# A change to a kernel

A Trainium2 kernel in raw Bass. Each change is traced through the code before it is run; then its result is given, and at the end why.

## The inputs

From the reference program:

~~~python
D_MODEL = 1024
BATCH = 1
SEQ = 2048
DEPTH = 2
CTX_LEN = 256
GRID_W = 64
N_MIXERS = 2
HGRN_HEADS = 8
HGRN_HEAD_DIM = D_MODEL // HGRN_HEADS
HGRN_WIDTH = HGRN_HEADS * HGRN_HEAD_DIM
CHUNK = 64
POOL_WINDOWS = (2, 4, 8, 16)
POOL_WIDTH = D_MODEL
POOL_GROUPS = len(POOL_WINDOWS)
POOL_GROUP_DIM = POOL_WIDTH // POOL_GROUPS
N_HGRN_LAYERS = (DEPTH + 1) // 2
N_POOL_LAYERS = DEPTH // 2
EPS = 1e-6
kernel_name = 'hybrid_hgrn2_pool_prefix_dit'
_drawn_inputs = setup_inputs
def setup_inputs(seed: int = 0) -> dict:
    key = jax.random.key(seed)
    ks = jax.random.split(key, 18)
    d, e, g = D_MODEL, HGRN_WIDTH, POOL_GROUP_DIM
    n = jax.random.normal
    return {
        'x': n(ks[0], (BATCH, SEQ, d), jnp.float32),
        'c': n(ks[1], (BATCH, d), jnp.float32),
        'ctx': n(ks[2], (BATCH, CTX_LEN, d), jnp.float32),
        'c_ctx': n(ks[3], (d,), jnp.float32),
        'ada_w': n(ks[4], (DEPTH, d, 3 * d), jnp.float32) * (0.5 * d ** -0.5),
        'ada_b': n(ks[5], (DEPTH, 3 * d), jnp.float32) * 0.02,
        'norm_w': 1.0 + 0.05 * n(ks[6], (DEPTH, d), jnp.float32),
        'hgrn_w_in': n(ks[7], (N_HGRN_LAYERS, d, 5 * e), jnp.float32) * d ** -0.5,
        'hgrn_lb_logits': 0.1 * n(ks[8], (N_HGRN_LAYERS, 2, e), jnp.float32),
        'hgrn_gnorm_w': 1.0 + 0.05 * n(ks[9], (N_HGRN_LAYERS, e), jnp.float32),
        'hgrn_w_out': n(ks[10], (N_HGRN_LAYERS, e, d), jnp.float32) * e ** -0.5,
        'pool_w_in': n(ks[11], (N_POOL_LAYERS, d, 2 * POOL_WIDTH), jnp.float32) * d ** -0.5,
        'pool_w_grp': n(ks[12], (N_POOL_LAYERS, POOL_GROUPS, g, g), jnp.float32) * g ** -0.5,
        'pool_scale': 1.0 + 0.05 * n(ks[13], (N_POOL_LAYERS, POOL_WIDTH), jnp.float32),
        'pool_w_out': n(ks[14], (N_POOL_LAYERS, POOL_WIDTH, d), jnp.float32) * POOL_WIDTH ** -0.5,
        'final_norm_w': 1.0 + 0.05 * n(ks[15], (d,), jnp.float32),
    }
def setup_inputs(seed=0):
    import zlib
    import numpy as np
    out = dict(_drawn_inputs(seed))
    spreads = {}
    factors = {'ctx': 8.0,
     'c_ctx': 8.0,
     'norm_w': 3.191,
     'hgrn_lb_logits': 8.0,
     'hgrn_gnorm_w': 5.732,
     'pool_scale': 6.186}
    for name, (base, spread) in spreads.items():
        noise = np.random.default_rng([zlib.crc32(name.encode()), seed]).standard_normal(out[name].shape)
        drawn = base * np.exp(spread * noise) if base else spread * noise
        out[name] = __import__('jax').numpy.asarray(drawn.astype(out[name].dtype))
    for name, factor in factors.items():
        out[name] = (out[name] * factor).astype(out[name].dtype)
    return out
~~~

## The kernel

This version passes the check below. Parts that the changes do not touch are left out, as marked.

~~~python
import concourse.bass as bass
from concourse import mybir
from contextlib import ExitStack
FP32 = mybir.dt.float32
FP32R = mybir.dt.float32r
BF16 = mybir.dt.bfloat16
U8 = mybir.dt.uint8
ALU = mybir.AluOpType
ACT = mybir.ActivationFunctionType
P = 128
D = 1024
KT = D // P
SEQ = 2048
CTX = 256
NCOL = CTX + SEQ
BLK = 512
NBLK = SEQ // BLK
HEADS = 8
CHUNK = 64
GRID_W = 64
# ... lines 21 to 24 left out
GROUPS = ([("v", "c")] + [("v", b) for b in range(NBLK)] + [("q", b) for b in range(NBLK)]
# ... lines 26 to 28 left out
NG = len(GROUPS)
SLICES = ["v", "q", "f", "b", "z"]
# ... lines 31 to 57 left out
def hybrid_kernel(nc, x, ctx, ada_w, ada_late, vecs, w_in, w_out, pool_w_in, pool_w_grp, pool_w_out,
# ... lines 59 to 64 left out
    with es:
        base0 = (nc.sbuf_base + 31) // 32 * 32
        top = nc.sbuf_usable_end
        cursor = [base0]
        def place(name, shape, dt):
            size = 4
            if dt == BF16:
                size = 2
            if dt == U8:
                size = 1
            n = size
            for s in shape[1:]:
                n *= s
            t = nc.alloc_sbuf_tensor_at(name, shape, dt, offset=cursor[0])
            cursor[0] += (n + 31) // 32 * 32
            assert cursor[0] <= top, (name, cursor[0], top)
            return t
        def sem(name):
            return es.enter_context(nc.semaphore(name))
        bank = [es.enter_context(nc.psum_tensor(f"bank{i}", [P, BLK], FP32)) for i in range(8)]
        PJ0, PJ1, TB, AB, U0, U1, OB, MB = range(8)
        MROW = (U0, OB, MB, PJ1)
# ... lines 87 to 100 left out
        held = cursor[0]
# ... lines 102 to 130 left out
        cursor[0] = late_at
        grow = place("grow", [4 * KT, P], FP32)
        cursor[0] = kp_at
        v_t = place("v_t", [P, BLK], FP32)
        cursor[0] = start_at
        xt0 = place("xt0", [P, 8, D], FP32)
        junk0 = place("junk0", [P, D], BF16)
        hf0_at = cursor[0]
        hf0 = place("hf0", [P, 2, BLK], FP32)
# ... lines 140 to 144 left out
        assert cursor[0] <= start_end
        cursor[0] = hf0_at
        maskf = place("maskf", [P, 2, P], FP32)
        cursor[0] = held
        ada_sb = place("ada_sb", [P, KT, 2, D], FP32)
        ada_hi = place("ada_hi", [P, 4, D], FP32R)
        ada_lo = place("ada_lo", [P, 4, D], FP32R)
# ... lines 152 to 159 stand in the diff
        wo_lo0 = place("wo_lo0", [P, KT, D], BF16)
        gateb = place("gateb", [P, D], FP32)
        og_bf = place("og_bf", [P, 2, KT, P], BF16)
        xn = place("xn", [P, 2, D], FP32)
        hf1_at = cursor[0]
        hf1 = place("hf1", [P, 2, KT, P], FP32)
        og = place("og", [P, 2, KT, P], FP32)
        og_hi = place("og_hi", [P, 2, KT, P], FP32R)
        og_lo = place("og_lo", [P, 2, KT, P], FP32R)
        xr = place("xr", [P, 3, D], FP32)
        cursor[0] = held
        wo_raw0 = place("wo_raw0", [P, KT, NCOL], FP32)[:, :, CTX + 2 * BLK:CTX + 4 * BLK]
        cursor[0] = hf1_at
        fwb = place("fwb", [P, D], FP32)
# ... lines 174 to 179 stand in the diff
        wo_raw1a = place("wo_raw1a", [P, 4, D], FP32)
        wo_hi, wo_lo = (wo_hi0, wo_hi1), (wo_lo0, wo_lo1)
        def wo_raw(layer, k):
            if layer == 0:
                return wo_raw0[:, k, :]
            return wo_raw1a[:, k, :] if k < 4 else wo_raw1b[:, k - 4, :]
        def slot0(n):
            return hf1_at + (n + 1) * 2 * D * 4
        cursor[0] = w_at
        py = place("py", [P, 2, 2, NBLK, BLK], FP32)
        pw_lo_b = place("pw_lo_b", [P, 6, 4, P], FP32R)
        pw_bf_b = place("pw_bf_b", [P, 6, 4, P], BF16)
        inv = place("inv", [P, 4, GRID_W], FP32)
        cursor[0] = w_at + 13 * D * 4
        pw_bf_a = place("pw_bf_a", [P, 2, 4, P], BF16)
        pw_hi_b = place("pw_hi_b", [P, 6, 4, P], FP32R)
        wgrp = place("wgrp", [P, 2, 2, 2 * P], FP32)
        assert cursor[0] <= slot0(0)
        cursor[0] = slot0(0)
        pw_raw = place("pw_raw", [P, 2, 4, P], FP32)
        pxa = place("pxa", [P, 2, BLK], FP32)
        assert cursor[0] == slot0(1)
        pw_hi_a = place("pw_hi_a", [P, 2, 4, P], FP32R)
        pxb = place("pxb", [P, 2, BLK], FP32)
        assert cursor[0] == slot0(2)
        pw_lo_a = place("pw_lo_a", [P, 2, 4, P], FP32R)
        upad = place("upad", [P, 2, 8, 80], FP32)
        dd = place("dd", [P, 2, 8, 80], FP32)
        def pw(which, m):
            a, b = {"hi": (pw_hi_a, pw_hi_b), "lo": (pw_lo_a, pw_lo_b), "bf": (pw_bf_a, pw_bf_b)}[which]
            return a[:, m, :, :] if m < 2 else b[:, m - 2, :, :]
        s = {}
        for n in """const_in vec_in set_pe set_act set_dve mod_done ahi_ready alo_ready mrow_act mrow_dve tr_done
# ... lines 213 to 217 left out
                    h1_ready pw_cut pw_part pl_chain p_ready y_mm y_read pclamped pln1p psg_ready gy_ready inv_in
                    fw_in zero_done fin_act head_vec c1_chain xn0 gy_mul0 h1_hi_ready cv_ready qp_ready h_mod""".split():
            s[n] = sem(n)
        for n, slots in (("ada_in", KT), ("x_in", 8), ("raw_in", 2), ("og_out", NBLK), ("ot_in", 2), ("xr_in", 3),
                         ("x1_out", 3), ("praw_in", 2), ("wgrp_in", 2), ("gy_out", 2 * NBLK), ("wo_in", 4), ("out_done", 3)):
# ... lines 223 to 229 left out
        def heads(e, body):
            for h in range(HEADS):
                body(h, h == 0, h == HEADS - 1)
        NT0 = NCOL // P
        NTL = SEQ // P
        GT0 = [(0, 2)] + [(2 + 4 * b, 4) for b in range(NBLK)]
        def load_x0(sp, t):
            if t >= 8:
                g = next(i for i, (a, n) in enumerate(GT0) if a <= t - 8 < a + n)
# ... lines 239 to 244 stand in the diff
            if i == 0:
                e.wait_ge(s["obf0_ready"], layer + 1)
            else:
                e.wait_ge(s["obf_ready"], (NTL - 1) * layer + i)
        def load_gated(sp, layer, i):
            n, t = NTL * layer + i, tile_of(i)
            if i >= 2:
                sp.wait_ge(s["olo_ready"], n - 1)
                bf_ready(sp, layer, i - 2)
            if i % 4 == 0:
                b = t // 4
                if layer == 0:
                    sp.wait_ge(s[f"og_out{b}"], 16 * HEADS)
                else:
                    for par in range(2):
                        sp.wait_ge(s[f"gy_out{NBLK * par + b}"], 16 * 2 * 2)
            src = (gt_d, gy_d)[layer]
            sp.dma_start(og[:, i % 2, :, :],
# ... lines 263 to 268 stand in the diff
                sp.dma_start(gy_d[row:row + P, b * BLK:(b + 1) * BLK],
                             py[:, g % 2, n // NBLK, b, :]).then_inc(s[f"gy_out{NBLK * (g % 2) + b}"], 16)
                if g == 3 and n == NBLK + 1:
                    sp.wait_ge(s["pw_cut"], 32)
                    load_gated(sp, 1, 0)
                    t = tile_of(0)
                    sp.wait_ge(s["p_ready"], 33)
                    sp.dma_start(xr[:, 0, :], x1_d[t * P:(t + 1) * P, :]).then_inc(s["xr_in0"], 16)
        def store_out(sp, i):
            sp.wait_ge(s["fin_act"], i + 1)
            t = tile_of(i)
            sp.dma_start(out[t * P:(t + 1) * P, :], xr[:, i % 3, :]).then_inc(s[f"out_done{i % 3}"], 16)
        def ppool_free(act, g, n):
            act.wait_ge(s["p_ready"], 1 + g * 8 + max(n - 1, 0))
        def gy_free(act, g, n):
            if n >= 2:
                act.wait_ge(s["gy_ready"], g * 8 + n - 1)
        rms_n = [0]
        def rms(act, src, junk, row, t):
# ... lines 288 to 290 left out
            act.activation(rstd[:, row, t:t + 1], ssq[:, row, t:t + 1], ACT.Ln, scale=1.0 / D,
                           bias=eps[:, 0:1]).then_inc(s["nrm_act"], 1)
# ... lines 293 to 300 left out
        def modulate_first(act, g):
            w = GT0[g][1] * P
            for k in range(KT):
# ... lines 304 to 308 left out
                act.activation(hf0[:, n % 2, 0:w], bank[(AB, U1)[n % 2]][:, 0:w], ACT.Identity,
                               scale=gmul[:, row, k:k + 1], bias=gadd[:, row, k:k + 1]).then_inc(s["h_mod"], 1)
# ... lines 311 to 313 left out
        def _(sp):
# ... lines 315 to 346 left out
            sp.wait_ge(s["proj_done"], (HEADS - 1) * NG + 21)
            for j in range(4):
                sp.dma_start(wo_raw0[:, 2 * j:2 * j + 2, :],
                             w_out[2 * j * P:2 * (j + 1) * P, :].rearrange("(k p) n -> p k n", p=P)
                             ).then_inc(s[f"wo_in{j}"], 16)
            sp.wait_ge(s["x_done"], NX * HEADS)
            load_gated(sp, 0, 0)
            sp.wait_ge(s["o_done"], NA * HEADS)
            sp.wait_ge(s["og_mul"], NBLK * HEADS)
# ... lines 356 to 358 left out
            for i in range(NTL):
# ... lines 360 to 362 left out
                if i >= 3:
                    sp.wait_ge(s[f"x1_out{i % 3}"], 16 * (i // 3))
                    sp.wait_ge(s["xn_ready"], i - 2)
                sp.dma_start(xr[:, i % 3, :], x[t * P:(t + 1) * P, :]).then_inc(s[f"xr_in{i % 3}"], 16)
            pw_v = pool_w_in.rearrange("(k p) n -> p k n", p=P)
            def load_slices(g, ms):
                for m in ms:
                    n = 8 * g + m
                    if n >= 2:
                        sp.wait_ge(s["pw_cut"], n - 1)
                    sl, half = m // 2, m % 2
# ... lines 374 to 376 left out
            sp.wait_ge(s["y_done"], NTL - 1)
            load_slices(0, range(2))
            sp.wait_ge(s["h1_ready"], 2 * NTL)
            for i in range(3):
                sp.wait_ge(s[f"x1_out{i}"], 16 * len(range(i, NTL, 3)))
            sp.dma_start(inv[:, :, :], inv_in.rearrange("(a g) w -> a g w", a=1).to_broadcast([P, 4, GRID_W])
                         ).then_inc(s["inv_in"], 16)
            for g in range(4):
                if g >= 2:
                    sp.wait_ge(s["y_mm"], 2 * NBLK * (g - 1))
                sp.dma_start(wgrp[:, g % 2, :, :],
                             pool_w_grp[g, :, :].rearrange("(k p) n -> p k n", p=P)).then_inc(s[f"wgrp_in{g % 2}"], 16)
                load_slices(g, range(2 if g == 0 else 0, 8))
                if g >= 1:
                    store_gy(sp, g - 1)
            for b in range(NBLK):
                sp.wait_ge(s[f"gy_out{b}"], 16 * 2 * 2)
            w_out_v = pool_w_out.rearrange("(k p) n -> p k n", p=P)
            for j in range(2):
# ... lines 396 to 404 stand in the diff
            sp.wait_ge(s["gy_ready"], 32)
            for i in range(NTL):
                if i + 1 < NTL:
                    load_gated(sp, 1, i + 1)
                t = tile_of(i)
# ... lines 410 to 414 left out
            store_out(sp, NTL - 1)
            for i in range(3):
                sp.wait_ge(s[f"out_done{i}"], 16 * len(range(i, NTL, 3)))
        @block.gpsimd
        def _(pool):
            pool.wait_ge(s["c1_chain"], 2)
            def cut_half(h, m):
# ... lines 422 to 433 left out
                pool.tensor_tensor(w_lo[:, b, :, :], raw, w_hi[:, b, :, :].bitcast(FP32),
                                   ALU.subtract).then_inc(s["w_cut"], 1)
            for m in range(3):
                cut_half(0, m)
            def head(h, first, last):
                for st in range(NG):
# ... lines 440 to 455 left out
                    for dh, m in CUTS.get(st, []):
                        if not (dh and last):
                            cut_half(h + dh, m)
            heads(pool, head)
            def round_gated(layer):
                for i in range(1, NTL):
                    n = NTL * layer + i
                    pool.wait_ge(s[f"ot_in{i % 2}"], 16 * (n // 2 + 1))
                    if i >= 2:
                        pool.wait_ge(s["y_done"], n - 1)
                    if n == 1:
                        pool.wait_ge(s["og_ready"], NBLK * HEADS)
                    pool.tensor_copy(og_bf[:, i % 2, :, :], og[:, i % 2, :, :]).then_inc(s["obf_ready"], 1)
            round_gated(0)
            for n in range(32):
# ... lines 471 to 481 stand in the diff
                pool.tensor_copy(pw("hi", m), raw).then_inc(s["pw_part"], 1)
                pool.tensor_copy(pw("bf", m), raw).then_inc(s["pw_part"], 1)
                pool.wait_ge(s["pw_part"], 2 * n + 1)
                pool.tensor_tensor(pw("lo", m), raw, pw("hi", m).bitcast(FP32),
                                   ALU.subtract).then_inc(s["pw_cut"], 1)
# ... lines 487 to 489 left out
        def _(act):
# ... lines 491 to 497 left out
            step(act.activation(sil[:, 0, :], vcol[:, R_C:R_C + 16], ACT.Exp, scale=-1.0))
            for n in range(2 * KT):
# ... lines 500 to 502 left out
                act.activation(ada_hi[:, n % 4, :], ada_sb[:, n // 2, n % 2, :], ACT.Copy).then_inc(s["ahi_ready"], 1)
# ... lines 504 to 514 left out
            def head(h, first, last):
                for st in range(NG):
# ... lines 517 to 521 left out
                    pj = bank[PJ0 + st % 2]
                    if kind == "v":
                        need(act, "v_tr", NV, h, st)
                        act.activation(v_t[:, 0:w], pj[:, 0:w], ACT.Copy).then_inc(s["proj_read"], 1)
                    else:
# ... lines 527 to 530 left out
                        if kind in "qz":
                            act.activation(xb[:, p, 0:w], pj[:, 0:w], ACT.Copy).then_inc(s["proj_read"], 1)
                        else:
                            ex.then_inc(s["proj_read"], 1)
                    fi = st - 1 - F0
                    if 0 <= fi < NF:
# ... lines 537 to 542 left out
                        act.activation(em[:, 0:n], mid, ACT.Exp).then_inc(s["small"], 1)
                        need(act, "centred", NF, h, fi + 1)
                        need(act, "small", NF, h, fi + 1)
                        act.activation(xa[:, p, 0:n * CHUNK], xb[:, p, 0:n * CHUNK], ACT.Exp).then_inc(s["e1_ready"], 1)
                        act.activation(kexp(p, n), xb[:, p, 0:n * CHUNK], ACT.Exp, scale=-1.0).then_inc(s["e_ready"], 1)
                    if X0 <= st < NG:
# ... lines 549 to 553 left out
                        act.activation(xa[:, p, 0:w], xa[:, p, 0:w], ACT.Ln, bias=1.0).then_inc(s["ln1p"], 1)
                        need(act, "ln1p", NX, h, xi + 1)
                        act.activation(xa[:, p, 0:w], xa[:, p, 0:w], ACT.Exp, scale=-1.0).then_inc(s["sg_ready"], 1)
                        if kind in "fb":
                            fi = st - F0
                            need(act, "f_ready", NF, h, fi + 1)
                            act.activation(xb[:, p, 0:w], xa[:, p, 0:w], ACT.Ln).then_inc(s["lf_ready"], 1)
                    fi = st - (F0 + 2)
                    if 0 <= fi < NF:
# ... lines 563 to 565 left out
                        act.activation(k_tok[:, fi % 2, 0:n, :],
                                       bank[TB][:, 0:n * P].rearrange("p (a b) -> p a b", b=P),
                                       ACT.Copy).then_inc(s["kt_ready"], 1)
# ... lines 569 to 572 left out
                    if 1 <= fi < 5:
# ... lines 574 to 576 left out
                        act.activation(o_t[:, b, :], bank[OB][:, :], ACT.Copy).then_inc(s["o_read"], 1)
# ... lines 578 to 582 left out
                    if 0 <= bi < NBLK:
# ... lines 584 to 595 left out
                        act.activation(hrs[:, :], hrs[:, :], ACT.Exp, scale=-0.5).then_inc(s["rs_ready"], 1)
# ... lines 597 to 606 left out
            def round_tile(layer, i):
                n = NTL * layer + i
                act.wait_ge(s[f"ot_in{i % 2}"], 16 * (n // 2 + 1))
                if i >= 2:
                    act.wait_ge(s["y_done"], n - 1)
                act.activation(og_hi[:, i % 2, :, :], og[:, i % 2, :, :], ACT.Copy).then_inc(s["ohi_ready"], 1)
                if i == 0:
                    act.activation(og_bf[:, 0, :, :], og[:, 0, :, :], ACT.Copy).then_inc(s["obf0_ready"], 1)
            def round_weights(layer, ks):
                for k in ks:
                    act.wait_ge(s[f"wo_in{k // 2}"], 16 * (layer + 1))
                    act.activation(wo_hi[layer][:, k, :], wo_raw(layer, k), ACT.Copy).then_inc(s["wo_cut"], 1)
            act.wait_ge(s["o_done"], NA * HEADS)
            round_weights(0, range(3))
            round_tile(0, 0)
            round_weights(0, range(3, KT))
            store_gated(act, HEADS, -1)
            for i in range(NTL + 1):
                if i + 1 < NTL:
                    round_tile(0, i + 1)
                if i < NTL:
                    t = tile_of(i)
# ... lines 629 to 633 left out
                if i >= 1:
                    n = i - 1
                    for k in range(KT):
                        if k % 4 == 0:
                            act.wait_ge(s["tr1_done"], 2 * n + k // 4 + 1)
                        if k == 0 and n >= 2:
                            act.wait_ge(s["h1_ready"], 2 * (n - 1))
                        mod = act.activation(hf1[:, n % 2, k, :], bank[TB + k // 4][:, k % 4 * P:(k % 4 + 1) * P],
# ... lines 642 to 674 stand in the diff
                    round_tile(1, i + 1)
                act.wait_ge(s["x1_ready"], NTL + i + 1)
                rms(act, xr[:, i % 3, :], xn[:, i % 2, :], 2, i)
        @block.vector
        def _(dve):
# ... lines 680 to 687 left out
            step(dve.memset(reset[:, 0:BLK:CHUNK], 0.0))
# ... lines 689 to 691 left out
            dve.tensor_copy(vcol[:, :], bank[TB][:, 0:R_ALL]).then_inc(s["set_dve"], 1)
            dve.wait_ge(s["set_dve"], 1)
            step(dve.tensor_scalar(lbt[:, 0, :], vcol[:, R_LB:R_LB + 16], 0.0, None, ALU.max))
            dve.tensor_tensor(lbt[:, 1, :], vcol[:, R_LB:R_LB + 16], lbt[:, 0, :], ALU.subtract
# ... lines 696 to 706 left out
            for n in range(2 * KT):
                dve.wait_ge(s["ahi_ready"], n + 1)
                dve.tensor_tensor(ada_lo[:, n % 4, :], ada_sb[:, n // 2, n % 2, :],
                                  ada_hi[:, n % 4, :].bitcast(FP32), ALU.subtract).then_inc(s["alo_ready"], 1)
# ... lines 711 to 721 left out
            for i in range(2):
                dve.tensor_copy(mrow[:, 1, i * BLK:(i + 1) * BLK], bank[MROW[2 + i]][0:4, :]).then_inc(s["mrow_dve"], 1)
# ... lines 724 to 751 left out
            def head(h, first, last):
# ... lines 753 to 755 left out
                for st in range(NG):
# ... lines 757 to 765 left out
                    if last and st == L0 + NLATE + 1:
                        dve.wait_ge(s["late_tr"], 1)
                        dve.tensor_copy(grow[:, :], bank[MB][0:4 * KT, 0:P]).then_inc(s["late_row"], 1)
# ... lines 769 to 786 left out
                    if 0 <= fb < NF:
# ... lines 788 to 794 left out
                        dve.tensor_tensor(b3, a3, a3[:, :, mid:mid + 1].to_broadcast([P, nch, CHUNK]),
                                          ALU.subtract).then_inc(s["centred"], 1)
# ... lines 797 to 894 left out
            def gate_out(h, bi):
# ... lines 896 to 899 left out
                dve.scalar_tensor_tensor(o_t[:, b, :], bank[MB][:, :], hg[:, 0:1], q_t[:, b, :],
                                         ALU.mult, ALU.mult).then_inc(s["og_ready"], 1)
            heads(dve, head)
            normalise_out(HEADS, -1)
            dve.wait_ge(s["late_sum"], HEADS + 1)
# ... lines 905 to 907 left out
            def rest_weights(layer, ks):
                for k in ks:
                    dve.wait_ge(s["wo_cut"], KT * layer + k + 1)
                    dve.tensor_tensor(wo_lo[layer][:, k, :], wo_raw(layer, k),
                                      wo_hi[layer][:, k, :].bitcast(FP32), ALU.subtract).then_inc(s["wo_ready"], 1)
            def rest_tile(layer, i):
                n = NTL * layer + i
                dve.wait_ge(s["ohi_ready"], n + 1)
                dve.tensor_tensor(og_lo[:, i % 2, :, :], og[:, i % 2, :, :], og_hi[:, i % 2, :, :].bitcast(FP32),
                                  ALU.subtract).then_inc(s["olo_ready"], 1)
            def add_residual(layer, i):
# ... lines 919 to 925 stand in the diff
                dve.wait_ge(s["yg_ready"], 2 * n + 2)
                dve.tensor_tensor(xr[:, i % 3, :], xr[:, i % 3, :], xn[:, i % 2, :], ALU.add).then_inc(s["x1_ready"], 1)
            rest_weights(0, range(3))
            rest_tile(0, 0)
            rest_weights(0, range(3, KT))
            gate_out(HEADS, -1)
            for b in range(NBLK):
                dve.wait_ge(s[f"og_out{b}"], 16 * HEADS)
            dve.wait_ge(s["gate_in"], 16)
            for i in range(NTL + 1):
                if i + 1 < NTL:
                    rest_tile(0, i + 1)
                if i < NTL:
                    if i >= 2:
                        dve.wait_ge(s["tr1_done"], 2 * (i - 1))
                    add_residual(0, i)
                    dve.wait_ge(s["nrm_act"], 3 * (NT0 + i + 1))
                    dve.tensor_scalar(xn[:, i % 2, :], xr[:, i % 3, :], rstd[:, 1, i:i + 1], None,
# ... lines 944 to 957 stand in the diff
                pc[0] += 1
                ins.then_inc(s["pl_chain"], 1)
                dve.wait_ge(s["pl_chain"], pc[0])
# ... lines 961 to 966 stand in the diff
                        cur = upad[:, n % 2, :, :]
                        size, i = 1, 0
                        while size < w:
                            ln = 80 - 2 * size + 1
                            link(dve.tensor_tensor(dd[:, i, :, 0:ln], cur[:, :, 0:ln], cur[:, :, size:size + ln],
# ... lines 972 to 974 left out
                        tgt = dd[:, i, :, 0:GRID_W]
                        link(dve.tensor_tensor(tgt, cur[:, :, 8 - w // 2:8 - w // 2 + GRID_W],
                                               inv[:, g:g + 1, :].to_broadcast([P, 8, GRID_W]), ALU.mult))
                        if g >= 2:
                            dve.wait_ge(s[f"gy_out{NBLK * (g % 2) + b}"], 16 * 2 * (g // 2))
                        dve.tensor_tensor(py[:, g % 2, sl, b, :].rearrange("p (r w) -> p r w", w=GRID_W),
                                          tgt, upad[:, n % 2, :, 8:8 + GRID_W], ALU.subtract
                                          ).then_inc(s["p_ready"], 1)
                        dve.wait_ge(s["p_ready"], 1 + 8 * g + n + 1)
                    else:
                        n = st - 8
                        o = sl - 2
                        if n < NBLK:
                            for oo in range(2):
                                dve.wait_ge(s["y_mm"], 8 * g + 2 * n + 2)
                                dve.tensor_scalar(py[:, g % 2, oo, b, :], bank[U0 + oo][:, :],
                                                  vcol[:, R_PS + 2 * g + oo:R_PS + 2 * g + oo + 1], None,
                                                  ALU.mult).then_inc(s["y_read"], 1)
                        dve.wait_ge(s["proj_read"], HEADS * NG + 16 * g + st + 1)
                        dve.tensor_scalar(pxa[:, n % 2, :], pxa[:, n % 2, :], CLAMP, None, ALU.min
                                          ).then_inc(s["pclamped"], 1)
                        dve.wait_ge(s["psg_ready"], 8 * g + n + 1)
                        dve.wait_ge(s["y_read"], 8 * g + min(2 * n + 2, 8))
                        dve.tensor_tensor(pxb[:, n % 2, :], pxb[:, n % 2, :], pxa[:, n % 2, :], ALU.mult
                                          ).then_inc(s["gy_mul0"], 1)
                        dve.wait_ge(s["gy_mul0"], 8 * g + n + 1)
                        dve.tensor_tensor(py[:, g % 2, o, b, :], py[:, g % 2, o, b, :], pxb[:, n % 2, :],
# ... lines 1002 to 1009 stand in the diff
                if i + 1 < NTL:
                    rest_tile(1, i + 1)
                add_residual(1, i)
                dve.wait_ge(s["nrm_act"], 3 * (NT0 + NTL + i + 1))
                dve.wait_ge(s["x1_ready"], NTL + i + 1)
# ... lines 1015 to 1017 left out
        def _(pe):
            def wide_parts(out_ap, hi, lo, m_hi, start):
                pe.matmul(out_ap, hi, m_hi, start=start, stop=False)
                pe.matmul(out_ap, lo, m_hi, start=False, stop=False)
            def narrow_part(out_ap, bf, m_lo, stop):
                return pe.matmul(out_ap, bf, m_lo, start=False, stop=stop)
            pe.wait_ge(s["vec_in"], 16)
            pe.wait_ge(s["const_in"], 32)
            pe.transpose(bank[TB][:, 0:R_ALL], vrow[:, :], ident[0:R_ALL, 0:R_ALL]).then_inc(s["set_pe"], 1)
            pe.wait_ge(s["set_dve"], 3)
            for n in range(2 * KT):
                k, half = n // 2, n % 2
                pe.wait_ge(s["alo_ready"], n + 1)
                for part in (ada_hi, ada_lo):
                    for i in range(2):
                        last = pe.matmul(bank[MROW[2 * half + i]][0:4, :], sil4[:, k, :],
                                         part[:, n % 4, i * BLK:(i + 1) * BLK], start=(k == 0 and part is ada_hi),
                                         stop=(k == KT - 1 and part is ada_lo), skip_group_check=True)
                last.then_inc(s["mod_done"], 1)
            pe.wait_ge(s["mrow_act"], 2)
            pe.wait_ge(s["mrow_dve"], 2)
            for j in range(2 * KT):
                last = pe.matmul(bank[TB][:, 2 * j:2 * j + 2], mrow[:, j // KT, j % KT * P:(j % KT + 1) * P],
                                 sel[:, :], start=(j == 0), stop=True, skip_group_check=True)
            last.then_inc(s["set_pe"], 1)
            def transposes(n0, ks, tiles, src, done, ready, ready_sem, hf_sem, banks):
                pe.wait_ge(ready_sem, ready)
                for k in ks:
# ... lines 1046 to 1048 left out
                    for i, t in enumerate(tiles):
                        last = pe.transpose(bank[banks[n % 2]][:, i * P:(i + 1) * P],
                                            src[:, t % 8, k * P:(k + 1) * P], ident[:, :])
                    last.then_inc(done, 1)
# ... lines 1053 to 1057 left out
            def project_wide(h, st, first):
                kind, blk = GROUPS[st]
                sl = SLICES.index(kind)
# ... lines 1061 to 1064 left out
                pj = bank[PJ0 + st % 2][:, 0:w]
# ... lines 1066 to 1072 left out
            def project_narrow(h, st):
                kind, blk = GROUPS[st]
                sl = SLICES.index(kind)
                w, col = width(blk), first_col(blk)
                pj = bank[PJ0 + st % 2][:, 0:w]
                for k in range(KT):
                    b = (2 * sl + k // 4) % RING
                    last = narrow_part(pj, w_bf[:, b, k % 4, :], h_lo[:, k, col:col + w], k == KT - 1)
                last.then_inc(s["proj_done"], 1)
            def turn_out(h, bi):
# ... lines 1083 to 1085 left out
                for j in range(4):
                    last = pe.transpose(bank[MB][:, j * P:(j + 1) * P], o_t[:, b, j * P:(j + 1) * P], ident[:, :])
                last.then_inc(s["o_tr"], 1)
            def head(h, first, last_head):
                for st in range(NG):
# ... lines 1091 to 1095 left out
                    if 1 <= st <= NV:
# ... lines 1097 to 1100 left out
                        for i in range(nt):
                            last = pe.transpose(bank[TB][:, i * P:(i + 1) * P], v_t[:, i * P:(i + 1) * P],
                                                ident[:, :])
                        last.then_inc(s["v_tr"], 1)
                    if L0 <= st < L0 + NLATE:
# ... lines 1106 to 1110 left out
                        for j in range(LCOL // P):
                            c = i * (LCOL // P) + j
                            last = pe.matmul(bank[MB][:, c:c + 1], ada1[:, j * P:(j + 1) * P], hv[:, 4:5],
                                             start=(c == 0), stop=True, skip_group_check=True)
                        last.then_inc(s["late_mm"], 1)
                    fi = st - (F0 + 2)
                    if 0 <= fi < NF:
# ... lines 1118 to 1121 left out
                        for j in range(2 if lat(fi) is None else 4):
                            last = pe.transpose(bank[TB][:, j * P:(j + 1) * P], kp[:, fi % 2, j * P:(j + 1) * P],
                                                ident[:, :])
                        last.then_inc(s["kt_tr"], 1)
                    fi = st - (F0 + 4)
                    if 0 <= fi < NF and lat(fi) is not None:
# ... lines 1128 to 1141 left out
                        for j in range(4):
                            last = pe.matmul(o[:, j * P:(j + 1) * P], am[:, 2 * d + ai % 2, j, :],
                                             v_tok[:, 2 + 4 * b + j, :], start=False, stop=True,
                                             skip_group_check=True)
                        last.then_inc(s["o_done"], 1)
                    fi = st - (F0 + 3)
                    if 0 <= fi < NF:
# ... lines 1149 to 1153 left out
                        for j in range(n):
                            for half in range(2):
                                r = slice(half * CHUNK, (half + 1) * CHUNK)
                                last = pe.matmul(bank[U0 + half][:, j * P:(j + 1) * P], k_tok[r, fi % 2, j, :],
                                                 v_tok[r, t0 + j, :], start=(j == 0), stop=True,
                                                 skip_group_check=True)
                        last.then_inc(s["u_done"], 1)
                    fi = st - (F0 + 2)
                    if 0 <= fi < NF:
                        if lat(fi) is not None:
                            ai = lat(fi)
                            need(pe, "a_masked", NA, h, ai)
                            for j in range(4):
                                last = pe.matmul(bank[AB][:, j * P:(j + 1) * P], kp[:, fi % 2, j * P:(j + 1) * P],
                                                 qp[:, ai % 2, j * P:(j + 1) * P], start=(j == 0), stop=True,
                                                 skip_group_check=True)
                            last.then_inc(s["a_done"], 1)
                    if st == 1 and not first:
                        turn_out(h, -1)
                    if last_head and st == L0 + NLATE:
                        pe.wait_ge(s["late_sum"], HEADS + 1)
                        pe.transpose(bank[MB][0:4 * KT, 0:P], late[:, :], ident[:, :]).then_inc(s["late_tr"], 1)
# ... lines 1176 to 1181 left out
                        turn_out(h, st - (F0 + 11))
            heads(pe, head)
            turn_out(HEADS, -1)
            def out_proj(layer, i):
                n = NTL * layer + i
# ... lines 1187 to 1209 stand in the diff
                    for j in range(2):
                        if n >= 1:
                            pe.wait_ge(s["hf1_ready"], 2 * n - 1 + j)
                        for k in range(4):
                            last = pe.transpose(bank[TB + j][:, k * P:(k + 1) * P],
# ... lines 1215 to 1255 stand in the diff
    import numpy as _np
    import concourse.bacc as _bacc
    from concourse import mybir as _mybir
    from concourse.bass_utils import run_bass_kernel_spmd as _run
    a = {k: _np.ascontiguousarray(v) for k, v in inputs.items()}
# ... lines 1261 to 1264 left out
    t = _np.arange(GRID_W)
    inv = _np.stack([1.0 / (_np.minimum(t - w // 2 + w, GRID_W) - _np.maximum(t - w // 2, 0))
                     for w in WINDOWS]).astype(_np.float32)
    host = [
        ("x", a["x"].reshape(SEQ, D)),
# ... lines 1270 to 1274 left out
        ("w_in", a["hgrn_w_in"][0].reshape(2, 4, P, NS, HEADS, P)[:, :, :, [W_COL[k] for k in SLICES]]
         .transpose(4, 3, 0, 2, 1, 5).reshape(HEADS, NHALF, P, 4 * P)),
# ... lines 1277 to 1295 left out
~~~

## The check

Each version is built for the chip and then run in the instruction-level simulator with its race detector on. The run must end, and the outputs must be finite and agree with the reference within bounds. A version can fail by a data race, a semaphore race, a deadlock, NaN or inf, wrong values, a read of memory that it has not written, or a refusal by the build. The simulator fills memory that was never written with NaN and refuses most reads of bytes that still belong to an earlier tile.

## Change 1, to the kernel above

~~~diff
--- before.py
+++ after.py
@@ -152,8 +152,8 @@
         mrow = place("mrow", [4, 2, D], FP32)
         assert cursor[0] <= after_h
         cursor[0] = held
-        h1_hi = place("h1_hi", [P, KT, SEQ], FP32R)
-        h1_lo = place("h1_lo", [P, KT, SEQ], BF16)
+        h1_hi = place("h1_hi", [P, NBLK, KT, BLK], FP32R)
+        h1_lo = place("h1_lo", [P, NBLK, KT, BLK], BF16)
         after_h1 = cursor[0]
         w_at = after_h1
         wo_hi0 = place("wo_hi0", [P, KT, D], FP32R)
@@ -174,6 +174,7 @@
         cursor[0] = held
         wo_raw1b = place("wo_raw1b", [P, 4, D], FP32)
         wo_hi1 = place("wo_hi1", [P, KT, D], FP32R)
+        cursor[0] = held + KT * SEQ * 4
         wo_lo1 = place("wo_lo1", [P, KT, D], BF16)
         assert cursor[0] <= after_h1
         cursor[0] = w_at
@@ -239,6 +240,8 @@
                 sp.wait_ge(s["tr_done"], KT * (g + 1))
             src = ctx[t * P:(t + 1) * P, :] if t < 2 else x[(t - 2) * P:(t - 1) * P, :]
             sp.dma_start(xt0[:, t % 8, :], src).then_inc(s[f"x_in{t % 8}"], 16)
+        def out_bank(layer, i):
+            return PJ0 if (i + layer) % 2 == 0 else OB
         def tile_of(i):
             return 4 * (NBLK - 1 - i // 4) + i % 4
         def bf_ready(e, layer, i):
@@ -263,6 +266,12 @@
                          src[:, t * P:(t + 1) * P].rearrange("(k p) n -> p k n", p=P)).then_inc(s[f"ot_in{i % 2}"], 16)
         def store_gy(sp, g):
             for n in range(2 * NBLK):
+                if g == 3 and n == NBLK:
+                    sp.wait_ge(s["proj_done"], HEADS * NG + 61)
+                    for j in range(2, 4):
+                        sp.dma_start(wo_raw1b[:, 2 * j - 4:2 * j - 2, :],
+                                     pool_w_out.rearrange("(k p) n -> p k n", p=P)[:, 2 * j:2 * j + 2, :]
+                                     ).then_inc(s[f"wo_in{j}"], 16)
                 sp.wait_ge(s["gy_ready"], 2 * NBLK * g + n + 1)
                 row = g * 2 * P + (n // NBLK) * P
                 b = NBLK - 1 - n % NBLK
@@ -396,9 +405,6 @@
                 sp.dma_start(wo_raw1a[:, 2 * j:2 * j + 2, :], w_out_v[:, 2 * j:2 * j + 2, :]).then_inc(s[f"wo_in{j}"], 16)
             store_gy(sp, 3)
             sp.wait_ge(s["proj_done"], HEADS * NG + 64)
-            for j in range(2, 4):
-                sp.dma_start(wo_raw1b[:, 2 * j - 4:2 * j - 2, :], w_out_v[:, 2 * j:2 * j + 2, :]
-                             ).then_inc(s[f"wo_in{j}"], 16)
             sp.dma_start(gateb[:, :], gate_d[3 * KT:4 * KT, :].rearrange("(a k) n -> a (k n)", a=1).to_broadcast([P, D])
                          ).then_inc(s["gate_in"], 16)
             sp.dma_start(fwb[:, :], final_w.to_broadcast([P, D])).then_inc(s["fw_in"], 16)
@@ -471,11 +477,13 @@
                 m = n % 8
                 pool.wait_ge(s[f"praw_in{n % 2}"], 16 * (n // 2 + 1))
                 if n == 2:
-                    pool.wait_ge(s["h1_ready"], 2 * NTL)
+                    pool.wait_ge(s["y_done"], NTL)
+                    pool.wait_ge(s["xn_ready"], NTL)
                     pool.wait_ge(s["x1_out0"], 16 * len(range(0, NTL, 3)))
                     pool.wait_ge(s["x1_out1"], 16 * len(range(1, NTL, 3)))
                     pool.wait_ge(s["x1_out2"], 16 * len(range(2, NTL, 3)))
                     pool.memset(upad[:, :, :, :], 0.0).then_inc(s["p_ready"], 1)
+                    pool.wait_ge(s["h1_ready"], 2 * NTL)
                 if n >= 8:
                     pool.wait_ge(s["proj_done"], HEADS * NG + NBLK * (n // 2 - 4 + 1))
                 raw = pw_raw[:, n % 2, :, :]
@@ -642,33 +650,35 @@
                                              ACT.Identity, scale=gmul[:, 2, k:k + 1], bias=gadd[:, 2, k:k + 1])
                         if k % 4 == 3:
                             mod.then_inc(s["hf1_ready"], 1)
-            with act.Fori(0, 2) as pair:
-                for par in range(2):
-                    g = 2 * pair + par
-                    for st in range(4 * NBLK):
-                        sl = st // NBLK
-                        act.wait_ge(s["proj_done"], HEADS * NG + g * 16 + st + 1)
-                        pj = bank[PJ0 + st % 2]
-                        if sl < 2:
-                            n = st
-                            ppool_free(act, g, n)
-                            act.activation(upad[:, n % 2, :, 8:8 + GRID_W],
-                                           pj[:, :].rearrange("p (r w) -> p r w", w=GRID_W),
-                                           ACT.Copy).then_inc(s["proj_read"], 1)
-                        else:
-                            n = st - 8
-                            gy_free(act, g, n)
-                            act.activation(pxa[:, n % 2, :], pj[:, :], ACT.Exp, scale=-1.0)
-                            act.activation(pxb[:, n % 2, :], pj[:, :], ACT.Copy).then_inc(s["proj_read"], 1)
-                            act.wait_ge(s["pclamped"], g * 8 + n + 1)
-                            act.activation(pxa[:, n % 2, :], pxa[:, n % 2, :], ACT.Ln, bias=1.0).then_inc(s["pln1p"], 1)
-                            act.wait_ge(s["pln1p"], g * 8 + n + 1)
-                            act.activation(pxa[:, n % 2, :], pxa[:, n % 2, :], ACT.Exp, scale=-1.0
-                                           ).then_inc(s["psg_ready"], 1)
-            act.wait_ge(s["proj_done"], HEADS * NG + 52)
-            round_tile(1, 0)
-            act.wait_ge(s["proj_done"], HEADS * NG + 64)
-            round_weights(1, range(KT))
+            for g in range(4):
+                for st in range(4 * NBLK):
+                    sl = st // NBLK
+                    if g == 3 and st == 14:
+                        act.wait_ge(s["proj_done"], HEADS * NG + 62)
+                        round_tile(1, 0)
+                        round_weights(1, range(2))
+                    if g == 3 and st == 15:
+                        act.wait_ge(s["proj_done"], HEADS * NG + 63)
+                        round_weights(1, range(2, 6))
+                    act.wait_ge(s["proj_done"], HEADS * NG + g * 16 + st + 1)
+                    pj = bank[PJ0 + st % 2]
+                    if sl < 2:
+                        n = st
+                        ppool_free(act, g, n)
+                        act.activation(upad[:, n % 2, :, 8:8 + GRID_W],
+                                       pj[:, :].rearrange("p (r w) -> p r w", w=GRID_W),
+                                       ACT.Copy).then_inc(s["proj_read"], 1)
+                    else:
+                        n = st - 8
+                        gy_free(act, g, n)
+                        act.activation(pxa[:, n % 2, :], pj[:, :], ACT.Exp, scale=-1.0)
+                        act.activation(pxb[:, n % 2, :], pj[:, :], ACT.Copy).then_inc(s["proj_read"], 1)
+                        act.wait_ge(s["pclamped"], g * 8 + n + 1)
+                        act.activation(pxa[:, n % 2, :], pxa[:, n % 2, :], ACT.Ln, bias=1.0).then_inc(s["pln1p"], 1)
+                        act.wait_ge(s["pln1p"], g * 8 + n + 1)
+                        act.activation(pxa[:, n % 2, :], pxa[:, n % 2, :], ACT.Exp, scale=-1.0
+                                       ).then_inc(s["psg_ready"], 1)
+            round_weights(1, range(6, KT))
             act.wait_ge(s["gy_ready"], 32)
             for i in range(NTL):
                 if i + 1 < NTL:
@@ -919,7 +929,7 @@
                 n = NTL * layer + i
                 dve.wait_ge(s["y_done"], n + 1)
                 for j in range(2):
-                    y = bank[(PJ0 if i % 2 == 0 else OB) + j]
+                    y = bank[out_bank(layer, i) + j]
                     c = slice(j * BLK, (j + 1) * BLK)
                     dve.tensor_tensor(xn[:, i % 2, c], y[:, :], gateb[:, c], ALU.mult).then_inc(s["yg_ready"], 1)
                 dve.wait_ge(s[f"xr_in{i % 3}"], 16 * (layer * len(range(i % 3, NTL, 3)) + i // 3 + 1))
@@ -944,14 +954,14 @@
                                       ALU.mult).then_inc(s["xn_ready"], 1)
                 if i >= 1:
                     n = i - 1
-                    cols = slice(tile_of(n) * P, (tile_of(n) + 1) * P)
+                    slot, cols = n // 4, slice(n % 4 * P, (n % 4 + 1) * P)
                     for j in range(2):
                         ks = slice(4 * j, 4 * j + 4)
                         dve.wait_ge(s["hf1_ready"], 2 * n + j + 1)
-                        dve.tensor_copy(h1_hi[:, ks, cols], hf1[:, n % 2, ks, :]).then_inc(s["h1_hi_ready"], 1)
+                        dve.tensor_copy(h1_hi[:, slot, ks, cols], hf1[:, n % 2, ks, :]).then_inc(s["h1_hi_ready"], 1)
                         dve.wait_ge(s["h1_hi_ready"], 2 * n + j + 1)
-                        dve.tensor_tensor(h1_lo[:, ks, cols], hf1[:, n % 2, ks, :],
-                                          h1_hi[:, ks, cols].bitcast(FP32), ALU.subtract).then_inc(s["h1_ready"], 1)
+                        dve.tensor_tensor(h1_lo[:, slot, ks, cols], hf1[:, n % 2, ks, :],
+                                          h1_hi[:, slot, ks, cols].bitcast(FP32), ALU.subtract).then_inc(s["h1_ready"], 1)
             dve.wait_ge(s["inv_in"], 16)
             pc = [0]
             def link(ins):
@@ -961,6 +971,11 @@
             def pool_group(g, w):
                 for st in range(4 * NBLK):
                     sl, b = st // NBLK, NBLK - 1 - st % NBLK
+                    if g == 3 and st == 14:
+                        rest_tile(1, 0)
+                        rest_weights(1, range(1))
+                    if g == 3 and st == 15:
+                        rest_weights(1, range(1, 5))
                     if sl < 2:
                         n = st
                         dve.wait_ge(s["proj_read"], HEADS * NG + 16 * g + st + 1)
@@ -1002,8 +1017,7 @@
                                           ALU.mult).then_inc(s["gy_ready"], 1)
             for g, w in enumerate(WINDOWS):
                 pool_group(g, w)
-            rest_tile(1, 0)
-            rest_weights(1, range(KT))
+            rest_weights(1, range(5, KT))
             dve.wait_ge(s["gate_in"], 32)
             dve.wait_ge(s["fw_in"], 16)
             for i in range(NTL):
@@ -1187,23 +1201,55 @@
                 pe.wait_ge(s["olo_ready"], n + 1)
                 if n >= 2:
                     pe.wait_ge(s["yg_ready"], 2 * (n - 1))
+                if layer == 1 and i == 1:
+                    pe.wait_ge(s["proj_read"], HEADS * NG + 64)
                 for k in range(KT):
                     if i == 0:
                         pe.wait_ge(s["wo_ready"], KT * layer + k + 1)
                     for j in range(2):
                         c = slice(j * BLK, (j + 1) * BLK)
-                        wide_parts(bank[(PJ0 if i % 2 == 0 else OB) + j][:, :], og_hi[:, i % 2, k, :],
+                        wide_parts(bank[out_bank(layer, i) + j][:, :], og_hi[:, i % 2, k, :],
                                    og_lo[:, i % 2, k, :], wo_hi[layer][:, k, c], k == 0)
                 bf_ready(pe, layer, i)
                 for k in range(KT):
                     for j in range(2):
                         c = slice(j * BLK, (j + 1) * BLK)
-                        last = narrow_part(bank[(PJ0 if i % 2 == 0 else OB) + j][:, :], og_bf[:, i % 2, k, :],
+                        last = narrow_part(bank[out_bank(layer, i) + j][:, :], og_bf[:, i % 2, k, :],
                                            wo_lo[layer][:, k, c], k == KT - 1)
                 last.then_inc(s["y_done"], 1)
+            def pool_project(g, st):
+                sl, b = st // NBLK, st % NBLK
+                if st % NBLK == 0:
+                    pe.wait_ge(s["pw_cut"], g * 8 + 2 * sl + 2)
+                if g == 0 and st < NBLK:
+                    pe.wait_ge(s["h1_ready"], 8 * (st + 1))
+                pe.wait_ge(s["proj_read"], HEADS * NG + g * 16 + st - 1)
+                pj = bank[PJ0 + st % 2]
+                for k in range(KT):
+                    m = 2 * sl + k // 4
+                    wide_parts(pj[:, :], pw("hi", m)[:, k % 4, :], pw("lo", m)[:, k % 4, :], h1_hi[:, b, k, :], k == 0)
+                for k in range(KT):
+                    m = 2 * sl + k // 4
+                    last = narrow_part(pj[:, :], pw("bf", m)[:, k % 4, :], h1_lo[:, b, k, :], k == KT - 1)
+                last.then_inc(s["proj_done"], 1)
+            def mix_group(g, i):
+                par, b = g % 2, NBLK - 1 - i
+                if i == 0:
+                    pe.wait_ge(s[f"wgrp_in{par}"], g // 2 * 16 + 16)
+                pe.wait_ge(s["p_ready"], 1 + g * 8 + NBLK + i + 1)
+                if i:
+                    pe.wait_ge(s["y_read"], g * 8 + 2 * i)
+                for o in range(2):
+                    for k in range(2):
+                        last = pe.matmul(bank[U0 + o][:, :], wgrp[:, par, k, o * P:(o + 1) * P],
+                                         py[:, par, k, b, :], start=(k == 0), stop=(k == 1))
+                    last.then_inc(s["y_mm"], 1)
             for i in range(NTL + 1):
                 if i < NTL:
                     out_proj(0, i)
+                else:
+                    pe.wait_ge(s["yg_ready"], 2 * (NTL - 1))
+                    pool_project(0, 0)
                 if i >= 1:
                     n = i - 1
                     pe.wait_ge(s["xn_ready"], n + 1)
@@ -1215,41 +1261,12 @@
                                                 xn[:, n % 2, (4 * j + k) * P:(4 * j + k + 1) * P], ident[:, :])
                         last.then_inc(s["tr1_done"], 1)
             pe.wait_ge(s["yg_ready"], 2 * NTL)
-            with pe.Fori(0, 2) as pair:
-                for par in range(2):
-                    g = 2 * pair + par
-                    for st in range(4 * NBLK + 1):
-                        if st < 4 * NBLK:
-                            sl, b = st // NBLK, NBLK - 1 - st % NBLK
-                            if st % NBLK == 0:
-                                pe.wait_ge(s["pw_cut"], g * 8 + 2 * sl + 2)
-                            if par == 0 and st < NBLK:
-                                pe.wait_ge(s["h1_ready"], 8 * (st + 1))
-                            pe.wait_ge(s["proj_read"], HEADS * NG + g * 16 + max(st - 1, 0))
-                            pj = bank[PJ0 + st % 2]
-                            for k in range(KT):
-                                m = 2 * sl + k // 4
-                                wide_parts(pj[:, :], pw("hi", m)[:, k % 4, :], pw("lo", m)[:, k % 4, :],
-                                           h1_hi[:, k, b * BLK:(b + 1) * BLK], k == 0)
-                            for k in range(KT):
-                                m = 2 * sl + k // 4
-                                last = narrow_part(pj[:, :], pw("bf", m)[:, k % 4, :],
-                                                   h1_lo[:, k, b * BLK:(b + 1) * BLK], k == KT - 1)
-                            last.then_inc(s["proj_done"], 1)
-                        if 8 <= st < 12:
-                            i = st - 8
-                            b = NBLK - 1 - i
-                            if i == 0:
-                                pe.wait_ge(s[f"wgrp_in{par}"], pair * 16 + 16)
-                            pe.wait_ge(s["p_ready"], 1 + g * 8 + NBLK + i + 1)
-                            if i:
-                                pe.wait_ge(s["y_read"], g * 8 + 2 * i)
-                            for o in range(2):
-                                for k in range(2):
-                                    last = pe.matmul(bank[U0 + o][:, :], wgrp[:, par, k, o * P:(o + 1) * P],
-                                                     py[:, par, k, b, :],
-                                                     start=(k == 0), stop=(k == 1))
-                                last.then_inc(s["y_mm"], 1)
+            for g in range(4):
+                for st in range(4 * NBLK):
+                    if g or st:
+                        pool_project(g, st)
+                    if 8 <= st < 12:
+                        mix_group(g, st - 8)
             for i in range(NTL):
                 out_proj(1, i)
 def kernel(**inputs):
~~~

### Trace

1. Hunks in order.
- `h1_hi`/`h1_lo` change from [KT, SEQ] to [NBLK, KT, BLK].
- `wo_lo1` moves to held + 65536.
- `out_bank` is new.
- `store_gy(3)` loads `wo_raw1b` at n == 4 behind `proj_done` +61; the later load is removed.
- Pool n == 2: waits on `y_done` and `xn_ready` come before the memset, and `h1_ready` comes after it.
- ACT: `Fori` is unrolled, and layer 1 rounding is split over g 3, st 14 and 15.
- DVE: h1 writes go by slot, and the rests are split over st 14 and 15.
- PE: `pool_project(0, 0)` runs before the last transposes, `proj_read` uses st - 1, layer 1 banks are swapped, and a wait on +64 is added.

2. Slot mapping. `tile_of(n)` = 4*(3 - n//4) + n%4, and the write uses `slot = n // 4` with columns n%4. Slot s therefore holds block 3-s. PE reads slot `st % NBLK`, where it formerly read block 3 - st%4, so the block is the same. Tile 0 goes to slot 0 columns 0:128, tile 6 to slot 1 columns 256:384, and tile 15 to slot 3 columns 384:512. DVE still names block `NBLK - 1 - st % NBLK`, so the data agree.

3. Bytes from held. An h1_hi slot is 8*512*4 = 16384, so h1_hi covers 0..65536. An h1_lo slot is 8192, so h1_lo covers 65536..98304. `wo_raw1b` is 0..16384, exactly hi slot 0. `wo_hi1` is 16384..49152: k 0..3 in slot 1, k 4..7 in slot 2. `wo_lo1` is 65536..81920: k 0..3 in lo slot 0, k 4..7 in lo slot 1. The end is below after_h1, so the assert holds.

4. Does `wo_raw1b` overwrite live h1? The last reader of slot 0 is g 3, st 12, whose increment makes `proj_done` 48+12+1 = 61, on the last matmul itself. The DMA waits for +61. Closed by `sp.wait_ge(s["proj_done"], HEADS * NG + 61)`.

5. `wo_hi1` k 0, 1 come after +62, which is st 13 done and slot 1 dead. k 2..5 come after +63, which is st 14 done and slot 2 dead. k 6, 7 follow ACT's own wait for +64. `wo_lo1` k 0 is written after `wo_cut` 9, which ACT signals after +62, so lo slot 0 (last read st 12) is dead. k 4 in lo slot 1 (last read st 13) is also behind +62. All are ordered through semaphores.

6. `round_tile(1, 0)` at st 14. From w_at, og[:,0] is 73728..77824 (pw_raw), og_hi[:,0] is 81920..86016 (pw_hi_a), og_bf[:,0] is 53248..55296 (pw_bf_a), and og_lo[:,0] is 90112..94208 (pw_lo_a). Those weights are m 0 and 1, used only for sl 0, finished at +52. `upad` starts at 94208 and `pxb` at 86016, so neither live buffer is touched. `og[:,0]` is loaded only after `pw_cut` 32.

7. Can the new waits at st 14 form a cycle? ACT needs `ot_in0` for n = 16. SP issues that load in `store_gy(3)` at n 5, after `gy_ready` 24+6 = 30. That is DVE st 13, which needs ACT only up to st 13. `load_gated(1, 0)` also needs gy_out3 and gy_out7 at 64; for g 3, block 3 is stored at n 0 and n 4, both earlier. DVE at st 14 waits for `ohi_ready` 17 and `wo_cut` 9, given by ACT before its own st 14 work.

8. At st 15 ACT cuts k 2..5. These need wo_in1 (loaded before `store_gy(3)`) and wo_in2 (n 4). +61 at n 4 needs PE st 12, which waits for `proj_read` +59, ACT st 10. ACT st 10 needs `gy_ready` 25, DVE st 8. None of these need SP past n 3. +63 needs `proj_read` +61 and +64 needs +62, both earlier ACT steps. DVE st 15 waits for `wo_cut` up to 13, which ACT reaches at k 4. ACT then needs `pclamped` for n 7, which DVE gives after its rests. No cycle.

9. `wo_raw1a` covers w_at 0..16384, which is `py[:, 0]`. Its load still follows gy_out0..3 at 64, and group 3 uses `py[:, 1]`.

10. Early `pool_project(0, 0)` writes PJ0. Its previous user is layer 0 tile 14; `yg_ready` 2*15 = 30 covers both of its reads. Tile 15 is being read in OB and MB, other banks. Its operands: `pw_cut` 2 and `h1_ready` 8, meaning tiles 0..3, which is slot 0.

11. Does that project wait on itself? `pw_cut` 2 comes from Pool n 0 and 1, whose raws SP loads after `y_done` 15; PE has issued tile 15's `out_proj`, giving 16. The pw_*_a bytes were tile 14's slot 0 operands, dead at `y_done` 15. Pool n 2's wait on h1_ready comes after both cuts. `h1_ready` 8 does not need tile 15. The DMA lines inside `load_slices` are left out.

12. `proj_read` at st - 1. For g 1, st 0: +15 means g 0 st 14 was read, the last user of PJ0. For st 1: +16 means st 15 was read, the last user of PJ1. For g 3, st 15: +62 covers st 13. For g 0, st 0 the value is -1, already passed, and step 10's `yg_ready` guards that bank. For st 1, `yg_ready` 32 stands before the loop.

13. Pool memset of upad, 94208..99328: it covers og_lo[:,1] and the start of xr[:,0]. `y_done` 16 ends the former. `xn_ready` 16 ends the DVE and ACT reads of the latter, since DVE waited for `nrm_act`; `x1_out0` 96 ends the store. `praw_in0` for n 2 also follows SP's wait for `h1_ready` 32, so the hoist hardly moves anything. The pw_*_b cuts of n 2 remain behind h1_ready.

14. Layer 1 banks. i 0 takes OB/MB, last used by layer 0 tile 15, read at `yg_ready` 32. i 1 takes PJ0/PJ1, guarded by `proj_read` +64, the last pool read. i 2 takes OB/MB with `yg_ready` 34, tile 16 read. DVE uses the same `out_bank`. The mix uses U0/U1 only. The Trainium skill's PSUM page says two engines must stay off one bank and quadrant at once; those waits do that.

15. Removed waits. SP keeps +64 before `gateb` (over pw_bf_b and inv) and `fwb` (over pw_hi_b and wgrp). ACT has +64 from st 15 before `round_tile(1, 1)`, which also follows `gy_ready` 32, freeing pxb. `wo_in` thresholds remain 32, and `wo_cut` and `wo_ready` are counted in k order 0..7 on both sides.

16. Weighing: no fault was found. The riskiest access is the early overwrite of h1 by `wo_raw1b` and `wo_hi1`, closed by the +61, +62 and +63 waits matching slots 0, 1 and 2. A cycle between ACT, SP and DVE at st 14 is the next risk, and the order in step 7 closes it. The forecast is that the version passes.

Verdict before the run: it passes the check (chance of passing: 90 in 100).

### Result

The version passed the check. It also gave the right result on a Trainium2 chip.

## Why change 1 passed

A near version failed with a data race:

~~~text
PsumBankConflict: PSUM bank conflict (core 0): PE WRITE(bank0) and the earlier Activation READ(bank0) both use PSUM bank 0, partitions 0-31, and nothing orders them: the earlier instruction is Activation instruction #1683 and engine PE is only synchronized with Activation instructions through #1680.
Prior Instruction I-5559 : ACT Activation out=[dt.float32@pxb_130_set:[[1024, 128], [1, 512]]] in=[dt.float32@bank0_set:[[512, 128], [1, 512]], 0, 1, 0] func=ActivationFunctionType.Copy  update:S[proj_read]++1
[cut]
~~~

From that version to this one:

~~~diff
--- before.py
+++ after.py
@@ -241,4 +241,6 @@
             src = ctx[t * P:(t + 1) * P, :] if t < 2 else x[(t - 2) * P:(t - 1) * P, :]
             sp.dma_start(xt0[:, t % 8, :], src).then_inc(s[f"x_in{t % 8}"], 16)
+        def out_bank(layer, i):
+            return PJ0 if (i + layer) % 2 == 0 else OB
         def tile_of(i):
             return 4 * (NBLK - 1 - i // 4) + i % 4
@@ -928,5 +930,5 @@
                 dve.wait_ge(s["y_done"], n + 1)
                 for j in range(2):
-                    y = bank[(PJ0 if i % 2 == 0 else OB) + j]
+                    y = bank[out_bank(layer, i) + j]
                     c = slice(j * BLK, (j + 1) * BLK)
                     dve.tensor_tensor(xn[:, i % 2, c], y[:, :], gateb[:, c], ALU.mult).then_inc(s["yg_ready"], 1)
@@ -1200,4 +1202,6 @@
                 if n >= 2:
                     pe.wait_ge(s["yg_ready"], 2 * (n - 1))
+                if layer == 1 and i == 1:
+                    pe.wait_ge(s["proj_read"], HEADS * NG + 64)
                 for k in range(KT):
                     if i == 0:
@@ -1205,5 +1209,5 @@
                     for j in range(2):
                         c = slice(j * BLK, (j + 1) * BLK)
-                        wide_parts(bank[(PJ0 if i % 2 == 0 else OB) + j][:, :], og_hi[:, i % 2, k, :],
+                        wide_parts(bank[out_bank(layer, i) + j][:, :], og_hi[:, i % 2, k, :],
                                    og_lo[:, i % 2, k, :], wo_hi[layer][:, k, c], k == 0)
                 bf_ready(pe, layer, i)
@@ -1211,5 +1215,5 @@
                     for j in range(2):
                         c = slice(j * BLK, (j + 1) * BLK)
-                        last = narrow_part(bank[(PJ0 if i % 2 == 0 else OB) + j][:, :], og_bf[:, i % 2, k, :],
+                        last = narrow_part(bank[out_bank(layer, i) + j][:, :], og_bf[:, i % 2, k, :],
                                            wo_lo[layer][:, k, c], k == KT - 1)
                 last.then_inc(s["y_done"], 1)
~~~

The weakest place is the first write of `out_proj(1, 0)`. Layer 1 rounding now sits inside the pool loop, before ACT's st 14 reads. In the old kernel `rest_tile(1, 0)` followed every `pool_group`, so `olo_ready` 17 implied that all pool banks had been read. Now `olo_ready` 17 and `wo_ready` 9 imply ACT only through the k = 0 weight cut.

In the near version `out_proj(1, 0)` used PJ0. The message names ACT #1683, a Copy from bank0 into `pxb`, with PE ordered only through #1680. After the k = 0 cut, ACT issues the k = 1 cut, the st 14 Exp and the st 14 Copy: 1680 + 3 = 1683, so the pair is very likely st 14's Copy and the first layer 1 matmul. PE's last `proj_read` wait, +62, covers only through st 13.

Here `return PJ0 if (i + layer) % 2 == 0 else OB` sends i = 0 to OB/MB, whose last read is covered by `yg_ready` 32. Bank PJ0 is written at i = 1. By then `wo_ready` 16, and explicitly `proj_read` +64, order PE after every pool read. DVE reads through the same `out_bank`.

The deciding rule is the message's: two engines' uses of one PSUM bank and quadrant need an order. The Trainium skill's PSUM page also states this.

The trace in hindsight. Step 14 decided it: i 0 in OB/MB behind `yg_ready` 32, i 1 in PJ0/PJ1 behind +64. Step 16 ranked the early overwrite of h1 as the riskiest access, while the near version's run shows the bank choice was a real hazard; step 14 had closed that. Step 14 did not note that `wo_ready` 16, awaited within i = 0, already puts PE behind ACT's last pool reads. Steps 4 to 8 hold on recount, and the pass settles the doubts about the h1 overwrite and the ACT, SP and DVE cycle for the simulator; the separate chip run gave the right result. Step 11 rested partly on left-out lines of `load_slices`.

To carry over. When rounding or other preparation moves ahead of the last reads of a PSUM bank, recheck which earlier reads the consumer's first wait still implies, and which bank its first matmul writes.
